# A change to a kernel

A Trainium2 kernel in raw Bass. Each change is traced through the code before it is run; then its result is given, and at the end why.

## The inputs

From the reference program:

~~~python
D_MODEL = 1024
BATCH = 1
SEQ = 1024
DEPTH = 1
GLA_HEADS = 4
GLA_KEY = D_MODEL // 2
GLA_VAL = D_MODEL
GLA_DK = GLA_KEY // GLA_HEADS
GLA_DV = GLA_VAL // GLA_HEADS
GLA_GATE_RANK = 16
GLA_GATE_NORM = 16.0
GLA_CHUNK = 64
GLA_NORM_EPS = 1e-5
RWKV_HEAD = 64
RWKV_DIM = D_MODEL
RWKV_HEADS = RWKV_DIM // RWKV_HEAD
DECAY_LORA = 64
AAA_LORA = 64
GATE_LORA = 128
RWKV_GN_EPS = 64e-5
D_FF = 4 * D_MODEL
NORM_EPS = 1e-6
GLA_SIZES = (GLA_KEY, GLA_KEY, GLA_VAL, GLA_VAL, GLA_GATE_RANK)
RWKV_SIZES = (RWKV_DIM, RWKV_DIM, RWKV_DIM, DECAY_LORA, AAA_LORA, GATE_LORA)
GATE_SIZES = (D_MODEL, D_MODEL)
GLA_WIDTH = 2 * GLA_KEY + 2 * GLA_VAL + GLA_GATE_RANK
RWKV_WIDTH = 3 * RWKV_DIM + DECAY_LORA + AAA_LORA + GATE_LORA
IN_WIDTH = GLA_WIDTH + RWKV_WIDTH + 2 * D_MODEL
kernel_name = "gla_rwkv7_gated_hybrid_block"
_drawn_inputs = setup_inputs
def setup_inputs(seed: int = 0) -> dict:
    key = jax.random.key(seed)
    ks = jax.random.split(key, 32)
    f32 = jnp.float32
    L, D = DEPTH, D_MODEL
    def nrm(k, shape, scale):
        return jax.random.normal(k, shape, f32) * scale
    return {
        "x": jax.random.normal(ks[0], (BATCH, SEQ, D), f32),
        "norm_mix": 1.0 + nrm(ks[1], (L, D), 0.05),
        "w_in": nrm(ks[2], (L, D, IN_WIDTH), D ** -0.5),
        "gla_a_w2": nrm(ks[3], (L, GLA_GATE_RANK, GLA_KEY), GLA_GATE_RANK ** -0.5),
        "gla_a_b": 0.5 + nrm(ks[4], (L, GLA_KEY), 0.1),
        "gla_norm": 1.0 + nrm(ks[5], (L, GLA_DV), 0.05),
        "rwkv_mu": jax.random.uniform(ks[6], (L, RWKV_WIDTH), f32, 0.0, 1.0),
        "rwkv_w0": -1.0 + nrm(ks[7], (L, RWKV_DIM), 0.5),
        "rwkv_w_w2": nrm(ks[8], (L, DECAY_LORA, RWKV_DIM), 0.5 * DECAY_LORA ** -0.5),
        "rwkv_a0": nrm(ks[9], (L, RWKV_DIM), 0.3),
        "rwkv_a_w2": nrm(ks[10], (L, AAA_LORA, RWKV_DIM), AAA_LORA ** -0.5),
        "rwkv_g_w2": nrm(ks[11], (L, GATE_LORA, RWKV_DIM), GATE_LORA ** -0.5),
        "rwkv_k_k": 0.85 + nrm(ks[12], (L, RWKV_DIM), 0.05),
        "rwkv_k_a": 1.0 + nrm(ks[13], (L, RWKV_DIM), 0.05),
        "rwkv_r_k": nrm(ks[14], (L, RWKV_HEADS, RWKV_HEAD), 0.1),
        "rwkv_ln_w": 1.0 + nrm(ks[15], (L, RWKV_DIM), 0.05),
        "rwkv_ln_b": nrm(ks[16], (L, RWKV_DIM), 0.02),
        "w_branch_gla": nrm(ks[17], (L, GLA_VAL, D), GLA_VAL ** -0.5),
        "w_branch_rwkv": nrm(ks[18], (L, RWKV_DIM, D), RWKV_DIM ** -0.5),
        "w_out": nrm(ks[19], (L, D, D), D ** -0.5),
        "norm_mlp": 1.0 + nrm(ks[20], (L, D), 0.05),
        "w_up": nrm(ks[21], (L, D, D_FF), D ** -0.5),
        "w_down": nrm(ks[22], (L, D_FF, D), D_FF ** -0.5),
        "norm_final": 1.0 + nrm(ks[23], (D,), 0.05),
    }
def setup_inputs(seed=0):
    import zlib
    import numpy as np
    out = dict(_drawn_inputs(seed))
    spreads = {}
    factors = {'gla_a_b': 3.564,
     'gla_norm': 3.329,
     'rwkv_w_w2': 3.047,
     'rwkv_k_k': 8.0,
     'rwkv_k_a': 3.264,
     'rwkv_ln_w': 3.95,
     'rwkv_ln_b': 8.0}
    for name, (base, spread) in spreads.items():
        noise = np.random.default_rng([zlib.crc32(name.encode()), seed]).standard_normal(out[name].shape)
        drawn = base * np.exp(spread * noise) if base else spread * noise
        out[name] = __import__('jax').numpy.asarray(drawn.astype(out[name].dtype))
    for name, factor in factors.items():
        out[name] = (out[name] * factor).astype(out[name].dtype)
    return out
~~~

## The kernel

This version passes the check below. Parts that the changes do not touch are left out, as marked.

~~~python
from contextlib import ExitStack
import concourse.bass as bass
from concourse import mybir
P = 128
F32 = mybir.dt.float32
F32R = mybir.dt.float32r
U32 = mybir.dt.uint32
ALU = mybir.AluOpType
ACT = mybir.ActivationFunctionType
D = 1024
SEQ = 1024
KT = D // P
HALF = 512
CHUNK = 128
NC = HALF // CHUNK
GLA_HEADS, GLA_DK, GLA_DV = 4, 128, 256
RANK = 16
RWKV_PAIRS = 8
HEAD = 64
# ... lines 20 to 23 left out
MU_R, MU_K, MU_V, W0, A0, K_K, K_A, R_K, LN_W, LN_B = range(10)
NPAR = 10
class Steps:
    def __init__(self, nc, sems, name, names):
        self.sem = sems.enter_context(nc.semaphore(name))
        self.names = {x: n for n, x in enumerate(names)}
        self.n = len(names)
        assert len(self.names) == self.n
        self.at = 0
    def start(self, eng):
        eng.sem_inc(self.sem, 2 * self.n)
    def done(self, ins, name):
        assert self.names[name] == self.at, (name, self.at)
        self.at = (self.at + 1) % self.n
        ins.then_inc(self.sem, 1)
    def need(self, eng, name, unit, back=0):
        eng.wait_ge(self.sem, unit * self.n + ((2 - back) * self.n + self.names[name] + 1))
    def need_before(self, eng, name, unit):
        self.need(eng, name, unit, 1)
def _prepare(nc, sems, d, hT, cst):
    ident = cst["ident"]
    with ExitStack() as ctx:
# ... lines 46 to 50 left out
        bank = [ctx.enter_context(nc.psum_tensor(f"p_ps{i}", [P, HALF], F32)) for i in range(4)]
        x_in = [sems.enter_context(nc.semaphore(f"x_in{t}")) for t in range(KT)]
        const_in = sems.enter_context(nc.semaphore("const_in"))
        squares = sems.enter_context(nc.semaphore("squares"))
        mean_eps = sems.enter_context(nc.semaphore("mean_eps"))
        root = sems.enter_context(nc.semaphore("root"))
        rstd = sems.enter_context(nc.semaphore("rstd"))
        scaled = sems.enter_context(nc.semaphore("scaled"))
        turned = sems.enter_context(nc.semaphore("turned"))
        evacuated = sems.enter_context(nc.semaphore("evacuated"))
# ... lines 61 to 109 left out
def _low_rank(nc, sems, d, hT, lora_wa, lora_g, gla_al, norms):
    with ExitStack() as ctx:
        sb = lambda n, s: ctx.enter_context(nc.sbuf_tensor(n, s, F32))
        w = sb("l_w", [P, KT, 272])
        raw = [sb(f"l_raw{i}", [P, 1 + SEQ]) for i in range(2)]
        diff = sb("l_diff", [P, SEQ])
        bank = [ctx.enter_context(nc.psum_tensor(f"l_ps{i}", [P, HALF], F32)) for i in range(6)]
        sem = lambda n: sems.enter_context(nc.semaphore(n))
        w_in, product, copied, zeroed, shifted, gated = map(sem, ("l_w_in", "l_product", "l_copied", "l_zeroed", "l_shifted", "l_gated"))
# ... lines 119 to 161 left out
def _gla(nc, sems, d, hT, gla_al, y_dram, cst):
    ident, ones = cst["ident"], cst["ones"]
    causal = cst["score_mask"][:, P:2 * P]
    with ExitStack() as ctx:
# ... lines 166 to 168 left out
        par = sb("g_par", [P, 3])
# ... lines 170 to 172 left out
        up, down, k_tok = (sb(n, [P, HALF]) for n in ("g_up", "g_down", "g_kt"))
        scores = sb("g_scores", [P, NC, CHUNK])
        small = sb("g_small", [P, 4 * NC])
        state = [sb(f"g_state{i}", [P, GLA_DV]) for i in range(2)]
        o, sq = sb("g_o", [P, 2, HALF]), sb("g_sq", [P, 2, HALF])
        rs = sb("g_rs", [P, HALF])
        bank = [ctx.enter_context(nc.psum_tensor(f"g_ps{i}", [P, HALF], F32)) for i in range(8)]
        touch = sb("g_touch", [P, 1])
        y_out = [sb(f"g_yout{h}", [P, 2, HALF]) for h in range(2)]
        stored = [sems.enter_context(nc.semaphore(f"g_stored{h}")) for h in range(2)]
        w_in = sems.enter_context(nc.semaphore("g_w_in"))
        zeroed = sems.enter_context(nc.semaphore("g_zeroed"))
# ... lines 185 to 193 left out
        def _(sp):
# ... lines 195 to 206 left out
        def _(pe):
            pe_s.start(pe)
            with pe.Fori(0, GLA_HEADS) as g:
                pe.wait_ge(w_in, g * 48 + 48)
                for h in range(2):
                    u = g * 2 + h
                    tok = slice(h * HALF, (h + 1) * HALF)
# ... lines 214 to 267 left out
        def _(act):
            act_s.start(act)
            with act.Fori(0, GLA_HEADS) as g:
                for h in range(2):
# ... lines 272 to 299 left out
                    for c in range(NC):
# ... lines 301 to 303 left out
                        act_s.done(nc.scalar.activation(state[(c + 1) % 2][:], bank[7][:, 0:GLA_DV], ACT.Copy,
                                                        scale=small[:, 3 * NC + c:3 * NC + c + 1]), f"state{c}")
# ... lines 306 to 314 left out
        def _(dve):
# ... lines 316 to 318 left out
            nc.vector.memset(scores[:], 0.0).then_inc(zeroed, 1)
            with dve.Fori(0, GLA_HEADS) as g:
                for h in range(2):
                    u = g * 2 + h
                    tok = slice(h * HALF, (h + 1) * HALF)
# ... lines 324 to 358 left out
                    dve_s.done(nc.vector.tensor_scalar(rs[:], bank[2][:], GLA_EPS, None, ALU.add), "var")
# ... lines 360 to 364 left out
                    for x in range(2):
                        dve_s.need(dve, f"n{x}", u)
                        if x == 0:
                            dve.wait_ge(stored[h], g * 16 + 16)
# ... lines 369 to 371 left out
def _chunk_small(nc, dve, dve_s, u, cum, out, less, small):
    c3 = cum[:].rearrange("p (c t) -> p c t", c=NC)
    mid, end = c3[:, :, CHUNK // 2 - 1:CHUNK // 2], c3[:, :, CHUNK - 1:CHUNK]
    s3 = small[:].rearrange("p (k c o) -> p k c o", k=4, o=1)
    dve_s.need(dve, "cum", u)
    dve_s.done(nc.vector.tensor_copy(s3[:, 0], mid), "mid")
# ... lines 378 to 383 left out
def _advance(steps, n):
    for _ in range(n if steps else 0):
        next(steps, None)
def _rwkv(nc, sems, d, hT, lora_wa, lora_g, y_dram, cst):
    ident, block_ones = cst["ident"], cst["block_ones"]
    with ExitStack() as ctx:
        sb = lambda n, s, dt=F32: ctx.enter_context(nc.sbuf_tensor(n, s, dt))
        t = lambda n: sb(n, [P, HALF])
        two = lambda n, s=(P, HALF): [sb(f"{n}{h}", list(s)) for h in range(2)]
        w = [sb(f"r_w{n}", [P, KT, P]) for n in range(3)]
        lora2, gate2 = sb("r_lora2", [P, P]), sb("r_gate2", [P, P])
        par_all, par_now = sb("r_par_all", [P, RWKV_PAIRS, NPAR]), two("r_par", (P, NPAR))
        half_par = sb("r_half_par", [P, 2])
        raw = [sb(f"r_raw{i}", [P, 1 + SEQ]) for i in range(3)]
        diff = [t(f"r_diff{n}") for n in range(3)]
        r, k, log_w, cum, from_mid, a, kk, sq, norm = map(t, ("r_r", "r_k", "r_lw", "r_cum", "r_fm", "r_a", "r_kk", "r_sq", "r_norm"))
        up, down, prev = map(t, ("r_up", "r_down", "r_prev"))
        gain = sq
        rk = from_mid
        v, k_bar, b_bar, gate, bonus = map(two, ("r_v", "r_kbar", "r_bbar", "r_gate", "r_bonus"))
        ar, small = two("r_ar", (P, NC, 2, CHUNK)), two("r_small", (P, 4 * NC))
        k_tok, b_tok, v_tok = map(t, ("r_kt", "r_bt", "r_vt"))
        scores = sb("r_scores", [P, 2 * NC, 4, CHUNK])
        tiles = lambda n: [sb(f"{n}{b}", [P, 4, CHUNK], F32R) for b in range(2)]
        a_hi, a_lo, invT, inv, prod = map(tiles, ("r_ahi", "r_alo", "r_invT", "r_inv", "r_prod"))
        inverseT = [sb(f"r_inverseT{b}", [P, 4, CHUNK]) for b in range(2)]
# ... lines 410 to 416 stand in the diff
        sem = lambda n: sems.enter_context(nc.semaphore(n))
        w_in = [sem(f"r_w_in{n}") for n in range(3)]
        lora2_in, gate2_in, par_in, zeroed = map(sem, ("r_lora2_in", "r_gate2_in", "r_par_in", "r_zeroed"))
# ... lines 420 to 453 stand in the diff
            def load(p):
                pf.need(sp, "a", p * 2, 1)
                sp.dma_start(lora2[:], d["rwkv_lora2"][bass.ds(p, 1)].rearrange("o p n -> p (o n)")).then_inc(lora2_in, 16)
                for n, name in enumerate(PROJ):
                    pf.need(sp, name, p * 2, 1)
                    sp.dma_start(w[n][:], d["w_rwkv"][bass.ds(p * 3 + n, 1)].rearrange("o p k n -> p (o k) n")).then_inc(w_in[n], 16)
                pf.need(sp, "gate", p * 2, 1)
# ... lines 461 to 467 stand in the diff
                load(p + 1)
                store(p)
            store(last)
            for h in range(2):
                sp.wait_ge(stored[h], 16 * RWKV_PAIRS + 16)
        @block.tensor
# ... lines 474 to 539 stand in the diff
                        if l == 1:
                            ab.need(pe, f"a_hi{b}", u)
# ... lines 542 to 548 stand in the diff
                            ab.need(pe, f"invT{l - 1}.{b}", u)
                        low, high = bank[4 + 2 * b], bank[5 + 2 * b]
                        pe.matmul(low[:], ident_r[:], invT[b][:].rearrange("p i t -> p (i t)"), start=True, stop=False, skip_group_check=True)
# ... lines 552 to 576 left out
                for c in range(NC):
# ... lines 578 to 580 left out
                    for hd in range(2):
                        hs = slice(hd * HEAD, (hd + 1) * HEAD)
# ... lines 583 to 588 stand in the diff
                    else:
                        db.need(pe, "start1", u)
# ... lines 591 to 596 stand in the diff
                        mm = pe.matmul(bank[5][:, hs], inverseT[c // 2][:, 2 * (c % 2) + hd, :], z[:, hs], start=True, stop=True)
                    pb.done(mm, f"u{c}")
                    for hd in range(2):
# ... lines 600 to 625 stand in the diff
                    gf.done(nc.gpsimd.tensor_tensor(diff[n][:], raw[n][:, h * HALF:(h + 1) * HALF],
                                                    raw[n][:, 1 + h * HALF:1 + (h + 1) * HALF], ALU.subtract), f"{name}_diff")
                    yield
            def back(p, h, fill):
                u = p * 2 + h
                pb.need(pool, "res1", u, 1)
                for b in ab2:
                    ab.need(pool, f"a_hi{b}", u)
                    db.need(pool, f"scores{4 * b + 3}", u)
                    gb.done(nc.gpsimd.tensor_tensor(a_lo[b][:], scores[:, 4 * b:4 * b + 4, 0, :], a_hi[b][:].bitcast(F32), ALU.subtract), f"a_lo{b}")
                _advance(fill, 100)
            walk(pool, front, back)
        @block.scalar
# ... lines 639 to 677 stand in the diff
                af.need(act, "norm_root", u)
                af.done(A(norm[:], norm[:], ACT.Ln), "norm_log")
# ... lines 680 to 695 stand in the diff
                    ab.done(A(a_hi[b][:], scores[:, 4 * b:4 * b + 4, 0, :], ACT.Copy), f"a_hi{b}")
                _advance(fill, 1)
                for l in levels:
# ... lines 699 to 705 stand in the diff
                _advance(fill, 1)
                af.need(act, "decay", u)
                for c in range(NC):
                    pb.need(act, f"z{c}", u)
                    ab.done(A(z[:], bank[4][:, 0:P], ACT.Copy), f"z{c}")
# ... lines 711 to 726 stand in the diff
            V = nc.vector
            for x in stored:
                dve.sem_inc(x, 16)
            V.memset(eps[:], GN_EPS).then_inc(zeroed, 1)
            V.tensor_scalar(ident_r[:], ident[:], 1.0, None, ALU.mult).then_inc(zeroed, 1)
            V.tensor_scalar(minus_r[:], ident[:], -1.0, None, ALU.mult).then_inc(zeroed, 1)
# ... lines 733 to 736 left out
            V.memset(scores[:], 0.0).then_inc(zeroed, 1)
            dve.wait_ge(zeroed, 9)
# ... lines 739 to 754 stand in the diff
                yield
                df.need(dve, "log_w", u)
# ... lines 757 to 767 left out
                df.done(V.tensor_scalar(gain[:], a[:], 1.0, par(K_A), ALU.subtract, ALU.mult), "k_gain")
                yield
                def shift(n, name, out):
                    gf.need(dve, f"{name}_diff", u)
                    df.done(V.scalar_tensor_tensor(out[:], diff[n][:], par((MU_K, MU_R, MU_V)[n]), raw[n][:, 1 + h * HALF:1 + (h + 1) * HALF],
                                                   ALU.mult, ALU.add), name)
                shift(0, "k", k)
                df.need(dve, "k", u)
                df.done(V.tensor_scalar(kk[:], k[:], par(K_K), None, ALU.mult), "kk")
                yield
                df.done(V.scalar_tensor_tensor(k[:], gain[:], 1.0, k[:], ALU.add, ALU.mult), "k_mod")
                yield
                af.need(dve, "down", u)
# ... lines 781 to 798 stand in the diff
                yield
                df.need(dve, "kk_unit", u)
                df.done(V.tensor_tensor(a[:], kk[:], a[:], ALU.mult), "b")
                df.need(dve, "b", u)
                df.done(V.tensor_tensor(b_bar[h][:], a[:], down[:], ALU.mult), "b_bar")
                yield
# ... lines 805 to 816 stand in the diff
                for j in range(2 * NC):
# ... lines 818 to 824 stand in the diff
                    db.need(dve, f"invT_mask{b}", u)
                    db.done(V.tensor_tensor(invT[b][:], invT[b][:].bitcast(F32), _over(ident[:], 4), ALU.add), f"invT0.{b}")
# ... lines 827 to 842 stand in the diff
                for hd in range(2):
                    hs = slice(hd * HEAD, (hd + 1) * HEAD)
                    if h == 0:
                        db.done(V.memset(state[0][hs, hs], 0.0), f"start{hd}")
# ... lines 847 to 852 stand in the diff
                    db.done(V.tensor_copy(uu[:], bank[5][:, 0:P]), f"u{c}")
                    pb.need(dve, f"s{c}", u)
                    if c == 0:
# ... lines 856 to 874 stand in the diff
        sb = lambda n, s: ctx.enter_context(nc.sbuf_tensor(n, s, F32))
        w = [sb(f"m_w{i}", [P, KT, 4 * P]) for i in range(2)]
        rwkvT = sb("m_rwkvT", [P, KT, SEQ])
        y_in = sems.enter_context(nc.semaphore("m_y_in"))
        gate = [[sb(f"m_g{i}{x}", [P, HALF]) for x in range(2)] for i in range(2)]
        bank = [ctx.enter_context(nc.psum_tensor(f"m_ps{i}", [P, HALF], F32)) for i in range(8)]
        w_in = [sems.enter_context(nc.semaphore(f"m_w_in{i}")) for i in range(2)]
        unit = [(i, h) for i in range(2) for h in range(2)]
        pe_s = Steps(nc, sems, "m_pe", [f"{x}{i}{h}" for i, h in unit for x in ("ga", "gb", "gla", "rwkv")])
        act_s = Steps(nc, sems, "m_act", [f"{x}{i}{h}" for i, h in unit for x in ("ga", "gb")])
        dve_s = Steps(nc, sems, "m_dve", [f"{x}{i}{h}" for i, h in unit for x in ("sa", "sb", "ma", "mb", "mix")])
# ... lines 886 to 888 left out
        def _(sp):
            sp.dma_start(glaT[:], d["y_gla"].rearrange("g x p t -> p (g x) t")).then_inc(y_in, 16)
            sp.dma_start(rwkvT[:], d["y_rwkv"].rearrange("k p t -> p k t")).then_inc(y_in, 16)
            with sp.Fori(0, 4) as n:
                for i in range(2):
                    pe_s.need_before(sp, f"rwkv{i}1", n)
                    sp.dma_start(w[i][:], d["w_merge"][bass.ds(n * 2 + i, 1)].rearrange("o p k n -> p (o k) n")).then_inc(w_in[i], 16)
        @block.tensor
        def _(pe):
            pe_s.start(pe)
            pe.wait_ge(y_in, 32)
            with pe.Fori(0, 4) as n:
                for i, h in unit:
                    if h == 0:
                        pe.wait_ge(w_in[i], n * 16 + 16)
# ... lines 904 to 911 left out
        def _(act):
# ... lines 913 to 920 left out
        def _(dve):
# ... lines 922 to 935 left out
def _residual(nc, sems, d, mixT, x1, h2T, cst):
    ident = cst["ident"]
    with ExitStack() as ctx:
# ... lines 939 to 942 left out
        bank = [ctx.enter_context(nc.psum_tensor(f"o_ps{i}", [P, HALF], F32)) for i in range(8)]
        sem = lambda n: sems.enter_context(nc.semaphore(n))
        w_in, product, added, squares, mean_eps, root, rstd, scaled, turned, evacuated = map(
# ... lines 946 to 949 left out
        def _(sp):
            sp.dma_start(w[:], d["w_out"]).then_inc(w_in, 16)
# ... lines 952 to 954 left out
        def _(pe):
            pe.wait_ge(w_in, 16)
# ... lines 957 to 976 left out
        def _(dve):
            for t in range(KT):
                dve.wait_ge(x_in[t], 16)
                for e in range(2):
# ... lines 981 to 983 left out
                    nc.vector.tensor_tensor(x1[:, t, s], bank[n % 8][:], x1[:, t, s], ALU.add).then_inc(added, 1)
            dve.wait_ge(squares, KT)
            nc.vector.tensor_scalar(ss[:], ss[:], 1.0 / D, NORM_EPS, ALU.mult, ALU.add).then_inc(mean_eps, 1)
            dve.wait_ge(root, 1)
            nc.vector.reciprocal(rs[:], rs[:]).then_inc(rstd, 1)
            dve.wait_ge(rstd, 1)
# ... lines 990 to 998 left out
        def _(act):
            for t in range(KT):
                act.wait_ge(added, 2 * t + 2)
                nc.scalar.activation(h2[:, t, :], x1[:, t, :], ACT.Square, accum_out=ss[:, t:t + 1]).then_inc(squares, 1)
            act.wait_ge(mean_eps, 1)
            nc.scalar.activation(rs[:], ss[:], ACT.Sqrt).then_inc(root, 1)
def _mlp(nc, sems, d, h2T, x1):
    with ExitStack() as ctx:
# ... lines 1007 to 1011 left out
        bank = [ctx.enter_context(nc.psum_tensor(f"f_ps{i}", [P, HALF], F32)) for i in range(8)]
# ... lines 1013 to 1015 left out
        pe_s = Steps(nc, sems, "f_pe", [f"up{n}" for n in range(N)] + [f"down{n}" for n in range(N)])
        act_s = Steps(nc, sems, "f_act", [f"relu{n}" for n in range(N)])
        dve_s = Steps(nc, sems, "f_dve", [f"sq{n}" for n in range(N)] + [f"add{n}" for n in range(N)])
        block = ctx.enter_context(nc.Block())
        @block.sync
        def _(sp):
# ... lines 1022 to 1029 left out
        def _(pe):
# ... lines 1031 to 1055 left out
        def _(act):
# ... lines 1057 to 1066 left out
        def _(dve):
# ... lines 1068 to 1079 left out
def _finish(nc, sems, d, x1):
    with ExitStack() as ctx:
# ... lines 1082 to 1085 left out
        sem = lambda n: sems.enter_context(nc.semaphore(n))
        gain_in, squares, mean_eps, root, rstd, scaled, stored = map(sem, ("e_gain_in", "e_squares", "e_mean", "e_root", "e_rstd", "e_scaled", "e_stored"))
        block = ctx.enter_context(nc.Block())
        @block.sync
        def _(sp):
# ... lines 1091 to 1096 left out
        def _(act):
# ... lines 1098 to 1114 left out
        cst = {n: sb(outer, f"c_{n}", s) for n, s in (("ident", [P, P]), ("ones", [P, P]), ("block_ones", [P, P]),
                                                       ("level_mask", [P, 7, P]), ("restart", [P, HALF]), ("norms", [P, 18]))}
        cst["score_mask"] = sb(outer, "c_score_mask", [P, 4 * P], U32)
        hT = sb(outer, "hT", [P, KT, SEQ])
        _prepare(nc, sems, d, hT, cst)
        with ExitStack() as ctx:
            lora_wa, lora_g = sb(ctx, "lora_wa", [P, SEQ]), sb(ctx, "lora_g", [P, SEQ])
# ... lines 1122 to 1141 left out
    w_in = a["w_in"][0]
# ... lines 1143 to 1145 left out
    rk, rv, rwl, rgl = rr + 1024, rr + 2048, rr + 3072, rr + 3200
# ... lines 1147 to 1191 left out
~~~

## The check

Each version is built for the chip and then run in the instruction-level simulator with its race detector on. The run must end, and the outputs must be finite and agree with the reference within bounds. A version can fail by a data race, a semaphore race, a deadlock, NaN or inf, wrong values, a read of memory that it has not written, or a refusal by the build. The simulator fills memory that was never written with NaN and refuses most reads of bytes that still belong to an earlier tile.

## Change 1, to the kernel above

~~~diff
--- before.py
+++ after.py
@@ -410,7 +410,7 @@
         ident_r, minus_r = sb("r_ident", [P, P], F32R), sb("r_minus", [P, P], F32R)
         z, uu = sb("r_z", [P, P]), sb("r_u", [P, P])
         state = [sb(f"r_state{i}", [P, P]) for i in range(2)]
-        y, ysq = t("r_y"), t("r_ysq")
+        y, ysq, ln = two("r_y"), t("r_ysq"), two("r_ln", (P, 2))
         y_out = two("r_yout")
         touch, eps = sb("r_touch", [P, 2 * NC]), sb("r_eps", [P, 1])
         bank = [ctx.enter_context(nc.psum_tensor(f"r_ps{i}", [P, HALF], F32)) for i in range(8)]
@@ -420,34 +420,38 @@
         stored = [sem(f"r_stored{h}") for h in range(2)]
         ab2, levels = range(2), range(1, LEVELS + 1)
         PROJ = ("k", "r", "v")
-        pf = Steps(nc, sems, "pe_front", ["w", "a", "k", "r", "norm", "v", "gate", "bonus"])
-        af = Steps(nc, sems, "act_front", ["w", "a", "k", "up", "down", "prev", "mid", "decay", "r", "kk_sq",
-                                           "norm_root", "norm_log", "norm_inv", "v", "gate"])
+        pf = Steps(nc, sems, "pe_front", ["w", "a", "k", "norm", "r", "v", "gate", "bonus"])
+        af = Steps(nc, sems, "act_front", ["w", "a", "up", "down", "k", "prev", "kk_sq", "mid", "decay",
+                                           "norm_root", "norm_log", "norm_inv", "r", "v", "gate"])
         gf = Steps(nc, sems, "pool_front", ["k_diff", "r_diff", "v_diff"])
         df = Steps(nc, sems, "dve_front", ["par", "half_par", "log_w", "cum", "mid", "from_mid", "to_end", "to_next", "from_prev",
-                                           "a", "k_gain", "k", "kk", "k_mod", "k_bar", "r", "r_up", "rk",
-                                           "norm_floor", "v", "kk_unit", "b", "b_bar", "a_prev", "bonus"])
-        pb = Steps(nc, sems, "pe_back", ["k_tok", "b_tok", "v_tok"] + [f"scores{j}" for j in range(2 * NC)] + ["inv0.0", "inv0.1"]
+                                           "a", "k_gain", "k", "kk", "k_mod", "k_bar", "norm_floor", "kk_unit", "b", "b_bar", "a_prev",
+                                           "r", "r_up", "rk", "v", "bonus", "ln"])
+        pb = Steps(nc, sems, "pe_back", ["k_tok", "b_tok"] + [f"scores{j}" for j in range(2 * NC)] + ["v_tok", "inv0.0", "inv0.1"]
                    + [f"{x}{l}.{b}" for l in levels for x in ("prod", "inv") for b in ab2]
                    + [f"{x}{b}" for x in ("res", "inverse") for b in ab2]
-                   + [f"{x}{c}" for c in range(NC) for x in ("z", "u", "s", "y")] + ["mean", "var"])
+                   + [f"{x}{c}" for c in range(NC) for x in ("z", "u", "s", "y")])
         ab = Steps(nc, sems, "act_back", ["k_tok", "b_tok", "v_tok", "a_hi0", "a_hi1"] + [f"invT{l}.{b}" for l in levels for b in ab2]
-                   + ["res0", "res1"] + [f"{x}{c}" for c in range(NC) for x in ("z", "s")] + ["y", "y_sq", "var_log", "rstd"])
+                   + ["res0", "res1"] + [f"{x}{c}" for c in range(NC) for x in ("z", "s")] + ["y"])
         gb = Steps(nc, sems, "pool_back", ["a_lo0", "a_lo1"])
         db = Steps(nc, sems, "dve_back", [f"scores{j}" for j in range(2 * NC)] + [f"{x}{b}" for b in ab2 for x in ("invT_mask", "invT0.")]
                    + ["inv0.0", "inv0.1"] + [f"{x}{l}.{b}" for l in levels for x in ("prod", "inv") for b in ab2]
-                   + ["inverse0", "inverse1", "start0", "start1"] + [f"{x}{c}" for c in range(NC) for x in ("u", "s")]
-                   + ["centred", "n", "affine", "plus", "out"])
+                   + ["inverse0", "inverse1", "start0", "start1"] + [f"{x}{c}" for c in range(NC) for x in ("u", "s")])
+        pn = Steps(nc, sems, "pe_norm", ["mean", "var"])
+        an = Steps(nc, sems, "act_norm", ["y_sq", "var", "var_log", "rstd"])
+        dn = Steps(nc, sems, "dve_norm", ["centred", "n", "affine", "plus", "out"])
         block = ctx.enter_context(nc.Block())
         end, last = f"y{NC - 1}", RWKV_PAIRS - 1
         def walk(eng, front, back):
-            for _ in front(0, 0):
+            for _ in front(0, 0, False):
                 pass
+            back(0, 0, front(0, 1, False))
             with eng.Fori(0, last) as p:
-                back(p, 0, front(p, 1))
-                back(p, 1, front(p + 1, 0))
-            back(last, 0, front(last, 1))
-            back(last, 1, None)
+                back(p, 1, front(p + 1, 0, True))
+                back(p + 1, 0, front(p + 1, 1, True))
+            back(last, 1, front(RWKV_PAIRS, 0, True, False))
+            for _ in front(RWKV_PAIRS, 1, True, False):
+                pass
         @block.sync
         def _(sp):
             sp.dma_start(par_all[:], d["rwkv_par"]).then_inc(par_in, 16)
@@ -461,7 +465,7 @@
                 sp.dma_start(gate2[:], d["rwkv_g2"][bass.ds(p, 1)].rearrange("o p n -> p (o n)")).then_inc(gate2_in, 16)
             def store(p):
                 for h in range(2):
-                    db.need(sp, "out", p * 2 + h)
+                    dn.need(sp, "out", p * 2 + h)
                     sp.dma_start(y_dram[bass.ds(p, 1), :, h * HALF:(h + 1) * HALF].rearrange("o p t -> p (o t)"), y_out[h][:]).then_inc(stored[h], 16)
             load(0)
             with sp.Fori(0, last) as p:
@@ -474,66 +478,101 @@
         def _(pe):
             pf.start(pe)
             pb.start(pe)
-            def front(p, h):
+            pn.start(pe)
+            def front(p, h, norm_, next_=True):
                 u = p * 2 + h
                 tok = slice(h * HALF, (h + 1) * HALF)
+                def low_rank(b, name, lhsT, rhs):
+                    return pf.done(pe.matmul(bank[b][:], lhsT, rhs, start=True, stop=True), name)
+                def project(name, free, first, end_):
+                    n = PROJ.index(name)
+                    if first == 0:
+                        free()
+                        pe.wait_ge(w_in[n], p * 16 + 16)
+                    for kt in range(first, end_):
+                        mm = pe.matmul(bank[0][:], w[n][:, kt, :], hT[:, kt, tok], start=kt == 0, stop=kt == KT - 1)
+                        if kt == KT - 1:
+                            pf.done(mm, name)
+                        yield
+                def var():
+                    if norm_:
+                        an.need(pe, "y_sq", u - 2)
+                        if next_:
+                            af.need(pe, "a", u)
+                        pn.done(pe.matmul(bank[1][:], block_ones[:], ysq[:], start=True, stop=True), "var")
+                if norm_:
+                    df.need(pe, "bonus", u, 1)
+                    ab.need(pe, "y", u - 2)
+                    pn.done(pe.matmul(bank[0][:], block_ones[:], y[h][:], start=True, stop=True), "mean")
+                yield
+                if not next_:
+                    var()
+                    return
                 af.need(pe, "gate", u, 1)
                 pe.wait_ge(lora2_in, p * 16 + 16)
-                pf.done(pe.matmul(bank[0][:], lora2[0:HEAD, :], lora_wa[0:HEAD, tok], start=True, stop=True), "w")
-                yield
-                df.need(pe, "bonus", u, 1)
-                pf.done(pe.matmul(bank[1][:], lora2[HEAD:P, :], lora_wa[HEAD:P, tok], start=True, stop=True), "a")
-                yield
-                for n, (name, free) in enumerate(zip(PROJ, ("w", "a", "r"))):
-                    af.need(pe, free, u)
-                    pe.wait_ge(w_in[n], p * 16 + 16)
-                    for kt in range(KT):
-                        mm = pe.matmul(bank[(0, 1, 1)[n]][:], w[n][:, kt, :], hT[:, kt, tok], start=kt == 0, stop=kt == KT - 1)
-                        if kt == KT - 1:
-                            pf.done(mm, name)
-                        if kt % 2:
-                            yield
-                        if name == "v" and kt == 3:
-                            af.need(pe, "k", u)
-                            af.need(pe, "kk_sq", u)
-                            pf.done(pe.matmul(bank[0][:], block_ones[:], sq[:], start=True, stop=True), "norm")
-                            yield
+                low_rank(1, "w", lora2[0:HEAD, :], lora_wa[0:HEAD, tok])
+                yield
+                free_k = lambda: dn.need(pe, "centred", u - 2) if norm_ else df.need(pe, "bonus", u, 1)
+                yield from project("k", free_k, 0, 1)
+                af.need(pe, "w", u)
+                low_rank(1, "a", lora2[HEAD:P, :], lora_wa[HEAD:P, tok])
+                yield
+                yield from project("k", None, 1, KT)
+                var()
+                yield
+                yield from project("r", lambda: af.need(pe, "k", u), 0, 3)
+                if norm_:
+                    an.need(pe, "var", u - 2)
+                else:
+                    af.need(pe, "a", u)
+                af.need(pe, "kk_sq", u)
+                low_rank(1, "norm", block_ones[:], sq[:])
+                yield
+                yield from project("r", None, 3, KT)
+                yield from project("v", lambda: af.need(pe, "r", u), 0, KT)
                 df.need(pe, "norm_floor", u)
                 pe.wait_ge(gate2_in, p * 16 + 16)
-                pf.done(pe.matmul(bank[0][:], gate2[:], lora_g[:, tok], start=True, stop=True), "gate")
+                low_rank(1, "gate", gate2[:], lora_g[:, tok])
                 yield
                 af.need(pe, "v", u)
                 df.need(pe, "rk", u)
-                pf.done(pe.matmul(bank[1][:], block_ones[:], rk[:], start=True, stop=True), "bonus")
+                low_rank(0, "bonus", block_ones[:], rk[:])
                 yield
             def back(p, h, fill):
                 u = p * 2 + h
-                ab.need(pe, "rstd", u, 1)
-                db.need(pe, "centred", u, 1)
-                df.need(pe, "bonus", u)
-                for n, (src, name) in enumerate(((k_bar[h], "k_tok"), (b_bar[h], "b_tok"), (v[h], "v_tok"))):
+                ab.need(pe, f"s{NC - 1}", u, 1)
+                db.need(pe, f"s{NC - 1}", u, 1)
+                for n, (src, name, ready) in enumerate(((k_bar[h], "k_tok", "k_bar"), (b_bar[h], "b_tok", "b_bar"))):
+                    df.need(pe, ready, u)
                     for c in range(NC):
                         s = slice(c * P, (c + 1) * P)
                         mm = pe.transpose(bank[4 + n][:, s], src[:, s], ident[:])
                     pb.done(mm, name)
+                df.need(pe, "r_up", u)
                 for j in range(2 * NC):
                     c, hd = j // 2, j % 2
                     rows = slice(hd * HEAD, (hd + 1) * HEAD)
-                    b = bank[(2, 3, 7)[j % 3]]
+                    b = bank[(2, 6, 3)[j % 3]]
                     if j >= 3:
                         db.need(pe, f"scores{j - 3}", u)
                     rhs = ar[h][rows, c, :, :].rearrange("p k t -> p (k t)")
                     pe.matmul(b[:, 0:2 * P], b_bar[h][rows, c * P:(c + 1) * P], rhs, start=True, stop=True)
                     mm = pe.matmul(b[:, 2 * P:4 * P], k_bar[h][rows, c * P:(c + 1) * P], rhs, start=True, stop=True)
                     pb.done(mm, f"scores{j}")
-                _advance(fill, 1)
-                ab.need(pe, "v_tok", u)
+                df.need(pe, "v", u)
+                ab.need(pe, "y", u, 1)
+                for c in range(NC):
+                    s = slice(c * P, (c + 1) * P)
+                    mm = pe.transpose(bank[7][:, s], v[h][:, s], ident[:])
+                pb.done(mm, "v_tok")
+                _advance(fill, 2)
+                ab.need(pe, "b_tok", u)
                 for b in ab2:
                     db.need(pe, f"invT0.{b}", u)
                     for i in range(4):
                         mm = pe.matmul(bank[4 + b][:, i * P:(i + 1) * P], invT[b][:, i, :], ident_r[:], start=True, stop=True)
                     pb.done(mm, f"inv0.{b}")
-                _advance(fill, 1)
+                ab.need(pe, "v_tok", u)
                 for l in levels:
                     for b in ab2:
                         db.need(pe, f"inv{l - 1}.{b}", u)
@@ -542,7 +581,7 @@
                         for i in range(4):
                             mm = pe.matmul(bank[2 + b][:, i * P:(i + 1) * P], a_hi[b][:, i, :], inv[b][:, i, :], start=True, stop=True)
                         pb.done(mm, f"prod{l}.{b}")
-                    _advance(fill, 1)
+                    _advance(fill, 2 if l <= 3 else 1)
                     for b in ab2:
                         db.need(pe, f"prod{l}.{b}", u)
                         if l > 1:
@@ -583,6 +622,7 @@
                         pe.matmul(bank[4][:, hs], scores[:, 2 * c + hd, 2, :], v_tok[:, c * P + hd * HEAD:c * P + (hd + 1) * HEAD],
                                   start=hd == 0, stop=False, skip_group_check=True)
                     pe.matmul(new[:, 0:P], k_tok[:, s], v_tok[:, s], start=True, stop=False)
+                    _advance(fill, 1)
                     if c:
                         ab.need(pe, f"s{c - 1}", u)
                         db.need(pe, f"s{c - 1}", u)
@@ -591,6 +631,7 @@
                     pb.done(pe.matmul(bank[4][:, 0:P], ar[h][:, c, 0, :], now[:], start=False, stop=True, skip_group_check=True), f"z{c}")
                     pe.matmul(new[:, 0:P], ident[:], now[:], start=False, stop=False)
                     pe.matmul(bank[7][:, s], now[:], ar[h][:, c, 1, :], start=True, stop=False, skip_group_check=True)
+                    _advance(fill, 1)
                     ab.need(pe, f"z{c}", u)
                     for hd in range(2):
                         hs = slice(hd * HEAD, (hd + 1) * HEAD)
@@ -600,26 +641,23 @@
                         hs = slice(hd * HEAD, (hd + 1) * HEAD)
                         pe.matmul(bank[7][hs, s], v_tok[:, c * P + hd * HEAD:c * P + (hd + 1) * HEAD], scores[:, 2 * c + hd, 3, :],
                                   start=False, stop=False, skip_group_check=True)
+                    _advance(fill, 1 if c < 3 else 0)
                     db.need(pe, f"u{c}", u)
                     pb.done(pe.matmul(new[:, 0:P], b_tok[:, s], uu[:], start=False, stop=True), f"s{c}")
                     for hd in range(2):
                         hs = slice(hd * HEAD, (hd + 1) * HEAD)
                         mm = pe.matmul(bank[7][hs, s], uu[:, hs], scores[:, 2 * c + hd, 1, :], start=False, stop=True, skip_group_check=True)
                     pb.done(mm, f"y{c}")
-                    if c:
-                        _advance(fill, 1)
                 _advance(fill, 100)
-                ab.need(pe, "y", u)
-                pb.done(pe.matmul(bank[2][:], block_ones[:], y[:], start=True, stop=True), "mean")
-                ab.need(pe, "y_sq", u)
-                pb.done(pe.matmul(bank[3][:], block_ones[:], ysq[:], start=True, stop=True), "var")
             walk(pe, front, back)
         @block.gpsimd
         def _(pool):
             gf.start(pool)
             gb.start(pool)
-            def front(p, h):
+            def front(p, h, norm_, next_=True):
                 u = p * 2 + h
+                if not next_:
+                    return
                 df.need(pool, "bonus", u, 1)
                 for n, name in enumerate(PROJ):
                     af.need(pool, name, u)
@@ -639,39 +677,62 @@
         def _(act):
             af.start(act)
             ab.start(act)
+            an.start(act)
             A = nc.scalar.activation
-            def front(p, h):
+            def front(p, h, norm_, next_=True):
                 u = p * 2 + h
                 sm = small[h]
+                def norm_ends():
+                    pn.need(act, "var", u - 2)
+                    an.need(act, "var", u - 2)
+                    an.done(A(ysq[:], ysq[:], ACT.Ln, bias=eps[:, 0:1]), "var_log")
+                    an.need(act, "var_log", u - 2)
+                    an.done(A(ysq[:], ysq[:], ACT.Exp, scale=-0.5), "rstd")
+                def square():
+                    dn.need(act, "centred", u - 2)
+                    dn.need(act, "n", u - 2, 1)
+                    an.done(A(ysq[:], y[h][:], ACT.Square, scale=0.125), "y_sq")
+                def variance():
+                    pn.need(act, "var", u - 2)
+                    an.done(A(ysq[:], bank[1][:], ACT.Copy), "var")
+                if not next_:
+                    square()
+                    variance()
+                    norm_ends()
+                    return
                 df.need(act, "bonus", u, 1)
-                db.need(act, "out", u, 2)
                 df.need(act, "half_par", u)
                 pf.need(act, "w", u)
-                af.done(A(log_w[:], bank[0][:], ACT.Tanh, scale=0.5, bias=half_par[:, 0:1]), "w")
+                af.done(A(log_w[:], bank[1][:], ACT.Tanh, scale=0.5, bias=half_par[:, 0:1]), "w")
                 yield
                 pf.need(act, "a", u)
                 af.done(A(a[:], bank[1][:], ACT.Tanh, scale=0.5, bias=half_par[:, 1:2]), "a")
                 yield
-                def evac(n, name):
+                if norm_:
+                    square()
+                yield
+                def evac(name):
                     pf.need(act, name, u)
-                    af.done(A(raw[n][:, 1 + h * HALF:1 + (h + 1) * HALF], bank[(0, 1, 1)[n]][:], ACT.Copy), name)
-                evac(0, "k")
-                yield
+                    af.done(A(raw[PROJ.index(name)][:, 1 + h * HALF:1 + (h + 1) * HALF], bank[0][:], ACT.Copy), name)
                 df.need(act, "from_mid", u)
                 af.done(A(up[:], from_mid[:], ACT.Exp), "up")
                 yield
                 af.done(A(down[:], from_mid[:], ACT.Exp, scale=-1.0), "down")
                 yield
+                evac("k")
+                yield
                 df.need(act, "from_prev", u)
                 af.done(A(prev[:], cum[:], ACT.Exp), "prev")
                 yield
+                if norm_:
+                    variance()
+                yield
+                df.need(act, "k_mod", u)
+                af.done(A(sq[:], kk[:], ACT.Square), "kk_sq")
+                yield
+                ab.need(act, f"s{NC - 1}", u, 2)
                 af.done(A(sm[:, 2 * NC:3 * NC], sm[:, 0:NC], ACT.Exp), "mid")
                 af.done(A(sm[:, 3 * NC:4 * NC], sm[:, NC:2 * NC], ACT.Exp), "decay")
-                yield
-                evac(1, "r")
-                yield
-                df.need(act, "k_mod", u)
-                af.done(A(sq[:], kk[:], ACT.Square), "kk_sq")
                 yield
                 df.need(act, "norm_floor", u)
                 af.done(A(norm[:], norm[:], ACT.Sqrt), "norm_root")
@@ -680,16 +741,22 @@
                 af.need(act, "norm_log", u)
                 af.done(A(norm[:], norm[:], ACT.Exp, scale=-1.0), "norm_inv")
                 yield
-                evac(2, "v")
+                evac("r")
+                yield
+                evac("v")
+                yield
+                if norm_:
+                    norm_ends()
                 yield
                 pf.need(act, "gate", u)
-                af.done(A(gate[h][:], bank[0][:], ACT.Copy), "gate")
+                dn.need(act, "out", u, 2)
+                af.done(A(gate[h][:], bank[1][:], ACT.Copy), "gate")
                 yield
             def back(p, h, fill):
                 u = p * 2 + h
                 for n, (out, name) in enumerate(((k_tok, "k_tok"), (b_tok, "b_tok"), (v_tok, "v_tok"))):
                     pb.need(act, name, u)
-                    ab.done(A(out[:], bank[4 + n][:], ACT.Copy), name)
+                    ab.done(A(out[:], bank[(4, 5, 7)[n]][:], ACT.Copy), name)
                 gb.need(act, "a_lo1", u, 1)
                 for b in ab2:
                     db.need(act, f"scores{4 * b + 3}", u)
@@ -699,7 +766,7 @@
                     for b in ab2:
                         pb.need(act, f"inv{l}.{b}", u)
                         ab.done(A(invT[b][:].rearrange("p i t -> p (i t)"), bank[4 + 2 * b][:], ACT.Copy), f"invT{l}.{b}")
-                    _advance(fill, (1, 1, 2, 3, 1, 0)[l - 1])
+                    _advance(fill, (1, 1, 2, 2, 2, 1)[l - 1])
                 for b in ab2:
                     pb.need(act, f"res{b}", u)
                     ab.done(A(prod[b][:].rearrange("p i t -> p (i t)"), bank[2 + b][:], ACT.Copy), f"res{b}")
@@ -711,16 +778,11 @@
                     pb.need(act, f"s{c}", u)
                     ab.done(A(state[(c + 1) % 2][0:HEAD, 0:HEAD], bank[(6, 3)[c % 2]][0:HEAD, 0:HEAD], ACT.Copy,
                               scale=small[h][0:HEAD, 3 * NC + c:3 * NC + c + 1]), f"s{c}")
-                    _advance(fill, (1, 1, 0, 0)[c])
+                    _advance(fill, (0, 1, 0, 0)[c])
                 pb.need(act, end, u)
-                ab.done(A(y[:], bank[7][:], ACT.Copy), "y")
+                dn.need(act, "plus", u, 2)
+                ab.done(A(y[h][:], bank[7][:], ACT.Copy), "y")
                 _advance(fill, 100)
-                db.need(act, "centred", u)
-                ab.done(A(ysq[:], y[:], ACT.Square, scale=0.125), "y_sq")
-                pb.need(act, "var", u)
-                ab.done(A(ysq[:], bank[3][:], ACT.Ln, bias=eps[:, 0:1]), "var_log")
-                ab.need(act, "var_log", u)
-                ab.done(A(ysq[:], ysq[:], ACT.Exp, scale=-0.5), "rstd")
             walk(act, front, back)
         @block.vector
         def _(dve):
@@ -739,16 +801,37 @@
             dve.wait_ge(par_in, 16)
             df.start(dve)
             db.start(dve)
+            dn.start(dve)
             ch = lambda x: x.rearrange("p (c t) -> p c t", c=NC)
-            def front(p, h):
+            def front(p, h, norm_, next_=True):
                 u = p * 2 + h
                 par = lambda i: par_now[h][:, i:i + 1]
+                def centre():
+                    pn.need(dve, "mean", u - 2)
+                    dn.done(V.scalar_tensor_tensor(y[h][:], bank[0][:], -1.0 / HEAD, y[h][:], ALU.mult, ALU.add), "centred")
+                def norm_ends():
+                    an.need(dve, "rstd", u - 2)
+                    dn.done(V.tensor_tensor(y[h][:], y[h][:], ysq[:], ALU.mult), "n")
+                    dn.need(dve, "n", u - 2)
+                    dn.done(V.tensor_scalar(y[h][:], y[h][:], ln[h][:, 0:1], ln[h][:, 1:2], ALU.mult, ALU.add), "affine")
+                    dn.need(dve, "affine", u - 2)
+                    dn.done(V.tensor_tensor(y[h][:], y[h][:], bonus[h][:], ALU.add), "plus")
+                    dn.need(dve, "plus", u - 2)
+                    dve.wait_ge(stored[h], p * 16)
+                    dn.done(V.tensor_tensor(y_out[h][:], y[h][:], gate[h][:], ALU.mult), "out")
+                if not next_:
+                    centre()
+                    norm_ends()
+                    return
                 pb.need(dve, end, u, 2)
                 ab.need(dve, f"s{NC - 1}", u, 2)
                 df.done(V.tensor_scalar(par_now[h][:], par_all[:, bass.ds(p, 1), :].rearrange("p o n -> p (o n)"), 1.0, None, ALU.mult), "par")
                 af.need(dve, "a", u, 1)
                 df.need(dve, "par", u)
                 df.done(V.tensor_scalar(half_par[:], par_now[h][:, W0:A0 + 1], 0.5, None, ALU.mult), "half_par")
+                yield
+                if norm_:
+                    centre()
                 yield
                 af.need(dve, "w", u)
                 df.done(V.tensor_scalar(log_w[:], log_w[:], -0.5 * DECAY, -0.5 * DECAY, ALU.mult, ALU.add), "log_w")
@@ -781,18 +864,8 @@
                 df.need(dve, "k_mod", u)
                 df.done(V.tensor_tensor(k_bar[h][:], k[:], down[:], ALU.mult), "k_bar")
                 yield
-                shift(1, "r", r)
-                yield
-                df.need(dve, "r", u)
-                af.need(dve, "up", u)
-                df.done(V.tensor_tensor(ar[h][:, :, 1, :], ch(r[:]), ch(up[:]), ALU.mult), "r_up")
-                yield
-                df.done(V.scalar_tensor_tensor(rk[:], r[:], par(R_K), k[:], ALU.mult, ALU.mult), "rk")
-                yield
                 pf.need(dve, "norm", u)
-                df.done(V.tensor_scalar(norm[:], bank[0][:], 1e-24, None, ALU.max), "norm_floor")
-                yield
-                shift(2, "v", v[h])
+                df.done(V.tensor_scalar(norm[:], bank[1][:], 1e-24, None, ALU.max), "norm_floor")
                 yield
                 af.need(dve, "norm_inv", u)
                 df.done(V.tensor_tensor(kk[:], kk[:], norm[:], ALU.mult), "kk_unit")
@@ -805,12 +878,25 @@
                 af.need(dve, "prev", u)
                 df.done(V.scalar_tensor_tensor(ar[h][:, :, 0, :], ch(kk[:]), -1.0, ch(prev[:]), ALU.mult, ALU.mult), "a_prev")
                 yield
+                shift(1, "r", r)
+                yield
+                df.need(dve, "r", u)
+                af.need(dve, "up", u)
+                df.done(V.tensor_tensor(ar[h][:, :, 1, :], ch(r[:]), ch(up[:]), ALU.mult), "r_up")
+                yield
+                df.done(V.scalar_tensor_tensor(rk[:], r[:], par(R_K), k[:], ALU.mult, ALU.mult), "rk")
+                yield
+                shift(2, "v", v[h])
+                yield
+                if norm_:
+                    norm_ends()
+                yield
                 pf.need(dve, "bonus", u)
-                df.done(V.tensor_tensor(bonus[h][:], bank[1][:], v[h][:], ALU.mult), "bonus")
+                df.done(V.tensor_tensor(bonus[h][:], bank[0][:], v[h][:], ALU.mult), "bonus")
+                df.done(V.tensor_scalar(ln[h][:], par_now[h][:, LN_W:LN_B + 1], 1.0, None, ALU.mult), "ln")
                 yield
             def back(p, h, fill):
                 u = p * 2 + h
-                par = lambda i: par_now[h][:, i:i + 1]
                 level = lambda l: _over(cst["level_mask"][:, l, :], 4)
                 tiled = lambda x: x.rearrange("p (i t) -> p i t", i=4)
                 gb.need(dve, "a_lo1", u, 1)
@@ -818,7 +904,7 @@
                     pb.need(dve, f"scores{j}", u)
                     V.memset(touch[:, j:j + 1], 0.0)
                     db.done(V.copy_predicated(scores[:, j].rearrange("p k t -> p (k t)"), cst["score_mask"][:],
-                                              bank[(2, 3, 7)[j % 3]][:]), f"scores{j}")
+                                              bank[(2, 6, 3)[j % 3]][:]), f"scores{j}")
                 for b in ab2:
                     db.need(dve, f"scores{4 * b + 3}", u)
                     db.done(V.tensor_tensor(invT[b][:], scores[:, 4 * b:4 * b + 4, 0, :], level(0), ALU.mult), f"invT_mask{b}")
@@ -827,16 +913,16 @@
                 for b in ab2:
                     pb.need(dve, f"inv0.{b}", u)
                     db.done(V.tensor_copy(inv[b][:].rearrange("p i t -> p (i t)"), bank[4 + b][:]), f"inv0.{b}")
-                _advance(fill, 1)
+                _advance(fill, 2)
                 for l in levels:
                     for b in ab2:
                         pb.need(dve, f"prod{l}.{b}", u)
                         db.done(V.tensor_tensor(prod[b][:], tiled(bank[2 + b][:]), level(l), ALU.mult), f"prod{l}.{b}")
-                    _advance(fill, 1)
+                    _advance(fill, (1, 1, 1, 0, 1, 1)[l - 1])
                     for b in ab2:
                         pb.need(dve, f"inv{l}.{b}", u)
                         db.done(V.tensor_copy(inv[b][:].rearrange("p i t -> p (i t)"), bank[5 + 2 * b][:]), f"inv{l}.{b}")
-                    _advance(fill, 1)
+                    _advance(fill, (1, 1, 0, 0, 1, 0)[l - 1])
                 for b in ab2:
                     pb.need(dve, f"inverse{b}", u)
                     db.done(V.tensor_copy(inverseT[b][:].rearrange("p i t -> p (i t)"), bank[4 + 2 * b][:]), f"inverse{b}")
@@ -847,6 +933,7 @@
                     else:
                         af.need(dve, "mid", u)
                         db.done(V.tensor_scalar(state[0][hs, hs], state[0][hs, hs], small[h][hs, 2 * NC:2 * NC + 1], None, ALU.mult), f"start{hd}")
+                _advance(fill, 1)
                 low = slice(HEAD, P)
                 for c in range(NC):
                     pb.need(dve, f"u{c}", u)
@@ -856,19 +943,8 @@
                         af.need(dve, "decay", u)
                     db.done(V.tensor_scalar(state[(c + 1) % 2][low, low], bank[(6, 3)[c % 2]][low, low],
                                             small[h][low, 3 * NC + c:3 * NC + c + 1], None, ALU.mult), f"s{c}")
-                    _advance(fill, 2)
+                    _advance(fill, (1, 2, 2, 2)[c])
                 _advance(fill, 100)
-                pb.need(dve, "mean", u)
-                db.done(V.scalar_tensor_tensor(y[:], bank[2][:], -1.0 / HEAD, y[:], ALU.mult, ALU.add), "centred")
-                ab.need(dve, "rstd", u)
-                db.done(V.tensor_tensor(y[:], y[:], ysq[:], ALU.mult), "n")
-                db.need(dve, "n", u)
-                db.done(V.tensor_scalar(y[:], y[:], par(LN_W), par(LN_B), ALU.mult, ALU.add), "affine")
-                db.need(dve, "affine", u)
-                db.done(V.tensor_tensor(y[:], y[:], bonus[h][:], ALU.add), "plus")
-                db.need(dve, "plus", u)
-                dve.wait_ge(stored[h], p * 16 + 16)
-                db.done(V.tensor_tensor(y_out[h][:], y[:], gate[h][:], ALU.mult), "out")
             walk(dve, front, back)
 def _merge(nc, sems, d, hT, glaT, mixT):
     with ExitStack() as ctx:
~~~

### Trace

1. The diff, in order.
- Tiles: `y` becomes two tiles, and `ln` is new (two [P, 2]).
- `Steps` lists: `pf`, `af`, `df`, `pb`, `ab` and `db` are reordered or cut. `pn`, `an` and `dn` are new.
- `walk`: fronts get `norm_` and `next_`; the loop is shifted by one unit; two trailing fronts run with pair 8.
- SP: `store` waits on `dn` "out".
- PE front: bank 0 takes mean, k, r, v, bonus; bank 1 takes w, a, var, norm, gate. PE back: scores move to banks 2, 6, 3 and v_tok to bank 7.
- Pool front: returns at once without `next_`.
- ACT front: gains square, variance and norm_ends. ACT back: loses them.
- DVE front: gains centre, norm_ends and an `ln` copy. DVE back: loses the norm; advance counts change.

2. Space. `y` grows by 2048 bytes and `ln` adds 16 bytes per partition. The printed tiles of this phase come to about 146 KB, and the printed constants with `hT` and the two `lora` tiles to about 50 KB. The total is near 192 KiB, against about 208 KiB usable, so this growth fits.

3. Which units are walked? The prologue runs front(0,0), then back(0,0) with front(0,1). Trip p=0 runs back(0,1) with front(1,0), then back(1,0) with front(1,1). Trip p=3 runs back(3,1) with front(4,0), then back(4,0) with front(4,1). Trip p=6 ends with back(7,0) and front(7,1). After the loop come back(7,1) with front(8,0,True,False) and then front(8,1,True,False). Each front norms unit u-2, so u=2..17 covers units 0..15. The coverage is complete.

4. Does the store count agree? The old wait was `p * 16 + 16` at the unit's own pair. Now p is one pair later, so `dve.wait_ge(stored[h], p * 16)` is the same number. At p=1 it asks for 16, met by the initial `sem_inc(x, 16)`. At p=8 it asks for 128 = 16 + 7 stores, which are pairs 0..6. That agrees.

5. Do the PE front's banks clear before reuse? Bank 1: w waits for `af` "gate" of u-1, a waits for "w", var waits for "a", norm waits for `an` "var" (or "a"), and gate waits for "norm_floor". Bank 0: mean waits for "bonus" of u-1, k for "centred", r for "k", v for "r", bonus for "v". In the fronts with `next_` set, each previous reader is named. The issue order w, a, k, norm, r, v, gate, bonus matches the `pf` list.

6. Do the PE back's banks clear? Bank 6 scores follow `ab` and `db` "s3" of u-1, which cover the state reads. Bank 7 v_tok follows `ab` "y" of u-1. Levels writing banks 6 and 7 follow "invT0" and "v_tok". These close.

7. Is `y[h]` overwritten while "out" still reads it? ACT's back waits only for `dn.need(act, "plus", u, 2)`, and "out" comes after "plus". However, ACT's gate step in front(u) has `dn.need(act, "out", u, 2)`, and that front is finished on ACT before back(u) writes `y[h]`. That closes it. `ysq` is guarded by `dn.need(act, "n", u - 2, 1)` before the next square.

8. Does every wait in the two trailing fronts have a producer? `start` adds 2n, and each unit adds n. `need` for unit v, back b, asks for v·n + (2-b)·n + index + 1. DVE signals `df` only past the `if not next_:` block; with `next_` False it runs `centre()`, `norm_ends()` and `return`. So `df` is signalled for units 0..15 and ends at 2n + 16n = 18n.

The PE front starts with:
`if norm_:`
`    df.need(pe, "bonus", u, 1)`
This stands before `if not next_:`, so it runs in the trailing fronts too.

A middle front, p=4, h=0: u=8 asks for 8n + n + idx + 1 = 9n + idx + 1, which is "bonus" of unit 7 and is produced. front(8,0): u=16 asks for 17n + idx + 1. This is "bonus" of unit 15, below 18n, and is met.

front(8,1): u = 8·2+1 = 17 asks for 17n + n + idx + 1 = 18n + idx + 1. "bonus" is the next-to-last name in `df`, so idx + 1 = n - 1 and the target is 19n - 1. The semaphore stops at 18n.

9. Could another increment fill that gap? `df` is advanced only by `df.done` and `df.start`, both on DVE. The trailing `centre` and `norm_ends` signal through `dn`. Nothing in the printed hunks adds a `df` step after unit 15, and the omitted DVE lines lie in the setup, the log_w part past the return, or other phases. The wait at u=17 has no producer.

10. What follows from it? PE stops before the `pn` "mean" of unit 15. DVE's `centre()` waits in `pn.need(dve, "mean", u - 2)` with u=17. ACT's `square()` waits for "centred". SP's `store(last)` waits for `dn` "out" of unit 15. All four stop for ever, and the block does not end. The other waits of that front, such as `ab.need(pe, "y", u - 2)`, name unit 15 and can be met, so this single line is the cause.

11. Is there anything earlier that orders less firmly? At u=16, var writes bank 1, last read by ACT's "gate" of unit 15, with `if next_:` skipping the `af` wait. PE waits for `an` "y_sq", which ACT issues after that gate. The PSUM page of the Trainium skill calls the ScalarE queue strict FIFO, so the later completion stands behind the gate read. The skill does not say how a detector credits that across two semaphores, which leaves a small chance of a race report. `ln[1]` of unit 15 is read late on the same DVE queue, but that read stands behind the stalled step.

12. Weighing. The unmet count of step 8 holds on every schedule, since it is arithmetic on the unit number. The point of step 11 is only possible, and the queue order speaks against it. The forecast is a deadlock in the last trailing front, with PE waiting for a "bonus" of a unit 16 that does not exist.

Verdict before the run: it deadlocks (chance of passing: 3 in 100).

### Result

The version failed with a data race.

~~~text
RaceCondition: Single-core race (core 0)
READ(r_v0) without proper synchronization with prior op WRITE(r_v0) which is DVE instruction #243, but this READ is only synchronized with DVE instructions through #242.
Prior Instruction I-4208 : DVE TensorScalarPtr wait:S[pool_front]>=9 out=[dt.float32@r_v0_set:[[512, 128], [1, 512]]] in=[dt.float32@r_diff2_set:[[512, 128], [1, 512]], dt.float32@r_par0_set+2:[[10, 128], [1, 1]], dt.float32@r_raw2_set+1:[[1025, 128], [1, 512]]] op0=AluOpType.mult reverse0=False op1=AluOpType.add reverse1=False apply_transpose=False is_tensor_scalar_addr=False is_scalar_tensor_tensor=True is_tensor_tensor_scan=False negate_second_output=False  update:S[dve_front]++1
Current Instruction I-4210 : DVE TensorTensor wait:S[pe_front]>=24 out=[dt.float32@r_bonus0_set:[[512, 128], [1, 512]]] in=[dt.float32@r_ps0_set:[[512, 128], [1, 512]], dt.float32@r_v0_set:[[512, 128], [1, 512]]] op=AluOpType.mult  update:S[dve_front]++1
~~~

## Trying a fix

The message's READ of `r_v0` is the "bonus" product; its `pe_front>=24` is 2·8 + 8. DVE #243 is the "v" write. PE's "bonus" waits for `df` "rk", the step before it, hence #242. Moving `shift(2, "v", v[h])` last lost the later `df` waits. DVE must wait for "v" where it is read. The final `norm_ends` likewise needs unit 15's "ln", which also covers `bonus[h]`.

Two hidden deadlocks follow. Step 8's wait asks for unit 16's "bonus"; bank 0's reader there is unit 14's "centred". In front(8,0), `_advance(fill, 2)` reaches `var()` before `inv0`, while DVE runs `centre()` after its `inv0` copies: PE, ACT and DVE wait in a circle. One extra yield puts `var()` in level 1.

~~~diff
--- before.py
+++ after.py
@@ -502,9 +502,13 @@
                         pn.done(pe.matmul(bank[1][:], block_ones[:], ysq[:], start=True, stop=True), "var")
                 if norm_:
-                    df.need(pe, "bonus", u, 1)
+                    if next_ or h == 0:
+                        df.need(pe, "bonus", u, 1)
+                    else:
+                        dn.need(pe, "centred", u - 2, 1)
                     ab.need(pe, "y", u - 2)
                     pn.done(pe.matmul(bank[0][:], block_ones[:], y[h][:], start=True, stop=True), "mean")
                 yield
                 if not next_:
+                    yield
                     var()
                     return
@@ -811,4 +815,5 @@
                     dn.done(V.scalar_tensor_tensor(y[h][:], bank[0][:], -1.0 / HEAD, y[h][:], ALU.mult, ALU.add), "centred")
                 def norm_ends():
+                    df.need(dve, "ln", u - 2)
                     an.need(dve, "rstd", u - 2)
                     dn.done(V.tensor_tensor(y[h][:], y[h][:], ysq[:], ALU.mult), "n")
@@ -892,4 +897,5 @@
                     norm_ends()
                 yield
+                df.need(dve, "v", u)
                 pf.need(dve, "bonus", u)
                 df.done(V.tensor_tensor(bonus[h][:], bank[0][:], v[h][:], ALU.mult), "bonus")
~~~

The "v" and "ln" waits name earlier DVE steps, so they can be met and order both reads. At u=17 the new "centred" target is 16n + 1, which unit 14 supplies. With the extra yield PE issues `inv0` and `prod1` before `var()`, so DVE can centre and ACT can square. No space changes. The remaining risk is the interleaving with left-out advances and level lines, which could hide another circle or an unordered access; a pass is the likelier result. Chance of passing: 77 in 100.

The patched version deadlocked.

~~~text
DeadlockException: Deadlock detected!
simulate(): machine quiescent with 15 timeline(s) still parked — deadlock:
  Core 0: ACT waits for PE, PE waits for ACT.
  The program has branches, so an instruction said to be still to come may never run.
  Core 0: ACT is stuck at I-3562 (Activation, kernel.py:783): pe_back (Sem142) is 157 and must be >= 158. 
~~~

### A second try, on top of the first

The race no longer shows; another fault that it hid now shows. `pb` has 57 names, so 157 = 114 + 43: unit 0 has finished "u0", and ACT waits for "s0". PE stands between them, at `_advance(fill, 1 if c < 3 else 0)`. Of PE's front(0,1) waits on ACT, only "v" on `af` "r" fits, step 22; the left-out lines then likely hold 8 advances. ACT has taken 11 steps; "r" is its 12th, taken only after "s1". That is a circle.

The changed advance counts set it off. PE issues the last "r" matmul at its second advance of c = 0, before needing `ab` "z0". So ACT can evacuate "r" between "z0" and "s0". The step after "s1" would then be "v", whose last matmul comes at c = 3; it moves behind "s2".

~~~diff
--- before.py
+++ after.py
@@ -780,8 +780,9 @@
                     pb.need(act, f"z{c}", u)
                     ab.done(A(z[:], bank[4][:, 0:P], ACT.Copy), f"z{c}")
+                    _advance(fill, 1 if c == 0 else 0)
                     pb.need(act, f"s{c}", u)
                     ab.done(A(state[(c + 1) % 2][0:HEAD, 0:HEAD], bank[(6, 3)[c % 2]][0:HEAD, 0:HEAD], ACT.Copy,
                               scale=small[h][0:HEAD, 3 * NC + c:3 * NC + c + 1]), f"s{c}")
-                    _advance(fill, (0, 1, 0, 0)[c])
+                    _advance(fill, (0, 0, 1, 0)[c])
                 pb.need(act, end, u)
                 dn.need(act, "plus", u, 2)
~~~

ACT evacuates "r" before it waits for "s0", so PE's "v" can begin. PE's 29th step, the last "v" matmul, falls at the first advance of c = 3, ahead of PE's need for "s2"; ACT can take it there. The total of ACT steps is unchanged. The count rests on 8 advances in left-out lines, inferred from the stall. Norm fronts and the trailing ones have not yet run, so a later circle or race remains possible. Chance of passing: 70 in 100.

The patched version passed the check.

The pass shows that waits and advances now agree with the checker; the patched version was not run on a chip. No hunk was tested alone, and the second try guessed at left-out advances. The advance counts were not the only change behind that ring: in the printed ACT front "r" also moved from the 8th step to the 12th. "The final `norm_ends` likewise needs unit 15's "ln"" is false: `db.need(dve, f"scores{4 * b + 3}", u)` in back(7,1) waits for later DVE steps, so that wait is extra order.

## Why change 1 failed

The deciding rule for the race, from the message and the Trainium skill's VectorE page alike, is that issue order does not make a same-engine read-after-write safe. Before the change "v" preceded "kk_unit" in `df`, so `df.need(dve, "kk_unit", u)` and the wait for "b" also counted "v". The page measured stale [P, 1] operands and tile tails; this full-tile, same-order read is not run, so harm on a chip is unclear.

The rule for the stalls is that a wait inside a fill holds back everything that the engine issues after it. A fill step may wait only for a step that its producer reaches without needing what stands behind that wait. Before the change PE's fill in this loop stood after `pb.done(mm, f"y{c}")`, so nothing from the next unit stood between "u0" and "s0".

The trace in hindsight. No step visited DVE's v-to-bonus pair. Step 1 reduced the moved DVE block to "gains centre, norm_ends and an `ln` copy", and step 5 tested only PSUM banks. That assumed the SBUF order survived the move. The printed DVE front, with "v" now after every `df` wait that DVE itself makes there, would have shown it.

The count of steps 8 and 9 holds. It is a second fault, which no run reached: the race ended the first run in unit 0, and both patched versions remove it with `if next_ or h == 0:` and `dn.need(pe, "centred", u - 2, 1)`.

Step 10 is false in calling that line the single cause, because by the printed order PE would stall one front earlier, at `var()` in front(8,0). No run reached that ring either.

Steps 5 and 6 named waits for banks 0, 1, 6 and 7 but not the place in the back where each fill step is issued. The first patched run showed a stall in unit 0, between "u0" and "s0". Walking PE's and ACT's `_advance` counts side by side was the missing work, and the left-out lines let it be done only by inference.

Step 12 therefore erred in ranking: it put a stall in the last front first, without checking unit 0 for races or rings. Step 11's suspicion drew no report: the patched version keeps "y_sq" as the wait of that `var()` and passes.

To carry over. When steps counted on one semaphore are reordered, check for each moved producer whether a reader, on the same queue or on another engine, relied on a wait for a later name, which no longer covers it. When the order of fill steps or the advance counts change, walk the engines' fills side by side for rings. Do both from the first unit, before ranking faults found in the last.
